# A change to a kernel

A Trainium2 kernel in raw Bass. Each change is traced through the code before it is run; then its result is given, and at the end why.

## The inputs

From the reference program:

~~~python
D_MODEL = 1024
BATCH = 1
SEQ = 2048
DEPTH = 1
DEC_BATCH = 8
DEC_SEQ = 4
PAST_LEN = 8192
PAGE_SIZE = 128
PLE_DIM = 256
EPS = 1e-6
A_HEADS = 4
A_DQK = 128
A_DV = 256
A_QK = A_HEADS * A_DQK
A_WIDTH = A_HEADS * A_DV
CONV_W = 4
CHUNK = 64
FORGET_BIAS = 3.0
B_HEADS = 8
B_KV = 2
B_HD = 128
B_WIDTH = B_HEADS * B_HD
IDX_HEADS = 8
IDX_DIM = 64
TOPK_MAX = 256
Q_BLOCK = 128
IN_SPLITS = (
    ('a_q', A_QK), ('a_k', A_QK), ('a_v', A_WIDTH), ('a_i', A_HEADS), ('a_f', A_HEADS),
    ('a_o', A_WIDTH), ('a_z', A_WIDTH),
    ('b_q', B_WIDTH), ('b_k', B_KV * B_HD), ('b_v', B_KV * B_HD), ('b_iq', IDX_HEADS * IDX_DIM),
    ('b_ik', IDX_DIM), ('b_iw', IDX_HEADS), ('b_z', B_WIDTH),
    ('g_a', D_MODEL), ('g_b', D_MODEL),
)
IN_COLS = sum(n for _, n in IN_SPLITS)
kernel_name = 'hybrid_mlstm_dsa_parallel_decode_step'
~~~

The reference program's inputs, by name, type and shape:

~~~text
x_prompt: float32 [1, 2048, 1024]
x_sample: float32 [8, 4, 1024]
cache_k: float32 [1, 640, 128, 2, 128]
cache_v: float32 [1, 640, 128, 2, 128]
cache_idx_k: float32 [1, 640, 128, 64]
page_table: int32 [8, 64]
state_C: float32 [1, 8, 4, 256, 128]
state_n: float32 [1, 8, 4, 128]
state_m: float32 [1, 8, 4]
state_conv: float32 [1, 8, 3, 1024]
p_prompt: float32 [1, 1, 2048, 256]
p_sample: float32 [1, 8, 4, 256]
w_in: float32 [1, 1024, 9296]
conv_w: float32 [1, 4, 1024]
conv_b: float32 [1, 1024]
if_bias: float32 [1, 8]
norm_a: float32 [1, 1024]
w_a_proj: float32 [1, 1024, 1024]
w_b_proj: float32 [1, 1024, 1024]
w_out: float32 [1, 1024, 1024]
norm_pre: float32 [1, 1024]
norm_post: float32 [1, 1024]
w_ple: float32 [1, 256, 1024]
w_ple_gate: float32 [1, 1024, 1024]
~~~

## The kernel

This version passes the check below. Parts that the changes do not touch are left out, as marked.

~~~python
import math
from contextlib import ExitStack
import concourse.bass as bass
from concourse import mybir
F32 = mybir.dt.float32
BF16 = mybir.dt.bfloat16
I32 = mybir.dt.int32
U32 = mybir.dt.uint32
ALU = mybir.AluOpType
ACT = mybir.ActivationFunctionType
AX_X = mybir.AxisListType.X
P = 128
D = 1024
KT = D // P
SEQ = 2048
NB = SEQ // P
DB, DT = 8, 4
SR = DB * DT
# ... lines 19 to 21 left out
GW = ROWS // G
EPS = 1e-6
AH, DQK, DV = 4, 128, 256
BH, KV, HD = 8, 2, 128
IH, ID = 8, 64
TOPK = 256
PAST = 8192
PAGE = 128
PAGES = PAST // PAGE
POOL = 640
PLE = 256
# ... lines 33 to 36 left out
C_BQ, C_BK, C_IQ, C_IK = 4104, 5128, 5640, 6152
C_BZ, C_GA = 6224, 7248
COLS = 9296
CH = 512
# ... lines 41 to 50 left out
def phase_semaphores(nc, ctx, phase, adopted=()):
# ... lines 52 to 56 left out
    def sem(name):
        taken.append(nc.alloc_semaphore(f"{phase}_{name}"))
        return taken[-1]
# ... lines 60 to 79 left out
        e for (n, g), (before, inside) in turns.items()
        for e in [("norm", t) for t in before] + [("prod", n, g, inside)]]
def transposed_projection_phase(nc, c, d):
    with ExitStack() as ctx:
        sb = lambda name, shape, dt=F32: ctx.enter_context(nc.sbuf_tensor(name, shape, dt))
        sem = phase_semaphores(nc, ctx, "transposed_projection")
# ... lines 86 to 109 left out
        pt = ctx.enter_context(nc.psum_tensor("pt", [P, 3, 512], F32))
        pz = pt[:, 2, 0:256].rearrange("p (x n h) -> p x n h", x=4, n=NB)
        pb = pt[:, 2, 256:384].rearrange("p (x h n) -> p x h n", x=2, h=4)
        w_loaded, ws_loaded = [sem(f"w_loaded{p}") for p in range(2)], sem("small_weights_loaded")
# ... lines 114 to 147 left out
        load_scores, move_candidates, count_pages, begin_take, take, finish_take, finish_places, keep, turn_rows = sample_selection(
            nc, c, d, lambda name, shape, dt=F32: sb("ss_" + name, shape, dt), sem, pt[:, 2, :])
# ... lines 150 to 181 left out
        def _(sp):
            def load(j, p, col):
                sp.wait_ge(group_mm, G * (2 * j + p - 1))
                sp.dma_start(wt[p][:, :, :], w_in[:, :, bass.ds(col, P)]).then_inc(w_loaded[p], 16)
# ... lines 186 to 189 left out
            for p in range(2):
                sp.dma_start(wt[p][:, :, :], w_in[:, :, p * P:(p + 1) * P]).then_inc(w_loaded[p], 16)
# ... lines 192 to 231 left out
            sp.dma_start(d["o_ik_prompt"].rearrange("a b (n q) e -> (a b q) n e", q=P),
                         c["sm"][:, 0:NB, 0:ID]).then_inc(sm_stored, 16)
            sp.dma_start(d["o_ik_sample"].rearrange("a b t e -> (a b t) e"), c["sm"][0:SR, NB, 0:ID]).then_inc(sm_stored, 16)
# ... lines 235 to 257 left out
        def _(pool):
            nc.gpsimd.memset(qs[:, 0:4], float(DQK) ** -0.5).then_inc(qs_set, 1)
# ... lines 260 to 320 left out
        def _(pe):
# ... lines 322 to 328 left out
            def tile(j, p, conv, warm):
                n = 2 * j + p
                pe.wait_ge(w_loaded[p], 16 * j + 16)
# ... lines 332 to 346 left out
                ins = nc.tensor.transpose(pg[:, G - 1, 24 * t:24 * t + 24], sconv[:, t * P:(t + 1) * P], c["ident"][0:24, 0:24])
            ins.then_inc(halo_t, 1)
            for kind, n, *group in starts:
# ... lines 350 to 354 left out
                if g == 0:
                    pe.wait_ge(w_loaded[n], 16)
# ... lines 357 to 372 left out
            pe.wait_ge(w_loaded[0], 16 * NP_CONV + 16)
# ... lines 374 to 377 left out
                ins = nc.tensor.transpose(pt[0:35, t // 4, (t % 4) * P:(t % 4 + 1) * P], raw35[:, t, :], c["ident"][:, :])
# ... lines 379 to 383 left out
                    nc.tensor.transpose(pz[:, x, n, :], src[0:4, n * P:(n + 1) * P], c["ident"][0:4, 0:4])
# ... lines 385 to 430 left out
        def _(act):
# ... lines 432 to 440 left out
            def copies(n):
                for g in range(G):
# ... lines 443 to 445 left out
                    nc.scalar.copy(u[n % 2][:, 3 + g * GW:3 + (g + 1) * GW], pg[:, g, 0:GW]).then_inc(group_out, 1)
# ... lines 447 to 451 left out
            def tile(j, p, conv, warm):
                n = 2 * j + p
                for g in range(G):
# ... lines 455 to 457 left out
                    nc.scalar.copy(u[p][:, g * GW:(g + 1) * GW], pg[:, g, 0:GW]).then_inc(group_out, 1)
# ... lines 459 to 461 left out
            for kind, n, *group in starts:
# ... lines 463 to 471 left out
                nc.scalar.copy(u[n][:, 3 + g * GW:3 + (g + 1) * GW], pg[:, v % G, 0:GW]).then_inc(group_out, 1)
# ... lines 473 to 479 left out
            for g in range(G):
                at = slice(g * GW, (g + 1) * GW)
                act.wait_ge(small_mm, g + 1)
                nc.scalar.copy(ki[0:SMALL_END, at], pg[0:SMALL_END, g, 0:GW]).then_inc(small_out, 1)
                nc.scalar.activation(gi[:, at], pg[ID:ID + 4, g, 0:GW], ACT.Identity, bias=gbias[:, 0:1]).then_inc(small_out, 1)
                nc.scalar.activation(gf[:, at], pg[AF_AT:SMALL, g, 0:GW], ACT.Identity, bias=gbias[:, 1:2]).then_inc(small_out, 1)
# ... lines 486 to 495 left out
            for h in range(2):
                nc.scalar.copy(rows35[:, h * 512:(h + 1) * 512], pt[0:35, h, :]).then_inc(raw_rows, 1)
# ... lines 498 to 504 left out
            for x in range(ITEMS):
                o = out[x % 2]
                for m in range(-1, 7):
                    act.wait_ge(group_mm, product_count(x, m))
                    src = pg[:, (8 * x + m + 1) % G, 0:GW]
                    if m < 0:
                        if x >= 2:
                            act.wait_ge(last_stored[x % 2], 16 * (x // 2))
                        nc.scalar.copy(last[x % 2], src).then_inc(group_out, 1)
# ... lines 514 to 521 left out
                    nc.scalar.copy(dst, src).then_inc(group_out, 1)
        @block.vector
        def _(dve):
# ... lines 525 to 595 left out
            for n in range(NB):
                at = slice(n * P, (n + 1) * P)
                nc.vector.tensor_tensor_scan(bt[:, at], ones[:, :], lf[:, at], 0.0, ALU.mult, ALU.add).then_inc(gate_step, 1)
# ... lines 599 to 602 left out
            nc.vector.tensor_copy(row[:, :, :, :], pz).then_inc(gate_row, 1)
# ... lines 604 to 622 left out
            def token_terms(gp):
                at = 4 * gp
# ... lines 625 to 631 left out
                dve.wait_ge(t_step, at + 1)
# ... lines 633 to 636 left out
                dve.wait_ge(t_step, at + 2)
# ... lines 638 to 654 left out
GATE_PASSES = len(GATE_WIDTHS)
# ... lines 656 to 674 left out
def projection_schedule(blocks):
# ... lines 676 to 678 left out
    steps, now, done, t, at, due = [], 0, [], 0, 0, 0
    for kind, n, m in projection_events():
        steps.append((kind, n, m))
        now += 42 if kind == "row" and n == 0 else weight[kind]
        while t < len(blocks) and now >= due:
# ... lines 684 to 687 left out
            if at == len(index[t]):
                done.append(max([now] + done[-1:]) + 86 * (blocks[t] + 1) + 150)
                t, at = t + 1, 0
# ... lines 691 to 696 left out
    after = dict(zip(order[0::2], order[1::2]))
# ... lines 698 to 704 left out
def row_projection_and_topk_phase(nc, c, d):
    with ExitStack() as ctx:
        sb = lambda name, shape, dt=F32: ctx.enter_context(nc.sbuf_tensor(name, shape, dt))
        turned_stored = c["turned_stored"]
        sem = phase_semaphores(nc, ctx, "row_projection_and_topk", [done for done, _ in turned_stored])
# ... lines 710 to 717 left out
        tc, at = [[None] * GATE_PASSES for _ in range(3)], 0
# ... lines 719 to 748 left out
        def av_room(pair):
            at = 4 * CH * ((pair + 1) % 2)
# ... lines 751 to 758 left out
        pi = ctx.enter_context(nc.psum_tensor("pi", [P, 2, 2, 512], F32))
# ... lines 760 to 837 left out
        def _(pe):
            piece = 0
            for kind, n, *step in tensor_schedule(schedule):
                if kind == "piece":
# ... lines 842 to 846 left out
                    for e in range(2):
                        half = slice(64 * e, 64 * e + 64)
# ... lines 849 to 919 left out
        def _(act):
# ... lines 921 to 930 left out
            for kind, n, *step in schedule:
                if kind == "piece":
# ... lines 933 to 940 left out
                    nc.scalar.activation(relu[piece % 2][:, :, 0:width], pi[:, piece % 2, :, 0:width], ACT.Relu,
                                         scale=float(ID) ** -0.5).then_inc(relu_step, 1)
# ... lines 943 to 952 left out
                if kind == "row":
# ... lines 954 to 957 left out
                    if n:
                        nc.scalar.copy(st_av[:, slot, 0:P], pr[:, b, 0:P]).then_inc(row_out, 1)
                        continue
                    nc.scalar.copy(st_kv[0:rows, slot, :], pr[0:rows, b, :]).then_inc(row_out, 1)
                elif kind == "av":
# ... lines 963 to 972 left out
                    nc.scalar.copy(dst, pr[:, b, :]).then_inc(row_out, 1)
                else:
# ... lines 975 to 985 left out
                    nc.scalar.copy(dst, pr[:, b, 0:GATE_WIDTHS[n % GATE_PASSES]]).then_inc(row_out, 1)
# ... lines 987 to 1169 left out
        self.sem, self.names, self.done = sem, list(names), 0
# ... lines 1171 to 1183 left out
def sample_events():
    at = {}
# ... lines 1186 to 1190 left out
        at[step] = e
# ... lines 1192 to 1228 left out
def prompt_mixing_phase(nc, c, d, first, load_first, inputs, load_inputs, load_memory, early):
    with ExitStack() as ctx:
        sb = lambda name, shape, dt=F32: ctx.enter_context(nc.sbuf_tensor("mix_" + name, shape, dt))
        gates_stored = c["gates_stored"]
        sem = phase_semaphores(nc, ctx, "prompt_mixing", gates_stored)
        ps = lambda name, shape: ctx.enter_context(nc.psum_tensor("mix_" + name, shape, F32))
# ... lines 1235 to 1263 left out
        VW = 4
        pw = [part(weights, "w", 2 * KV, 60) for _ in range(VW)]
# ... lines 1266 to 1318 left out
        def load_decay(eng, i):
            rows = slice(i * P, (i + 1) * P)
            eng.dma_start(gb[i % 2][:, :, :], d["g_scr"][0:1, :, rows].to_broadcast([P, AH, P])).then_inc(g_loaded[i % 2], 16)
# ... lines 1322 to 1327 left out
        def _(sp):
# ... lines 1329 to 1345 left out
            def load_resident(lo, hi):
                at = slice(lo * P, hi * P)
                sp.dma_start(kT[:, :, at], d["qt"][T_BK:T_IQ, :, at].rearrange("k p s -> p k s")).then_inc(k_resident[lo > 0], 16)
# ... lines 1349 to 1380 left out
        def _(pool):
# ... lines 1382 to 1393 left out
            def mask_decay(i):
                p = i % 2
                pool.wait_ge(g_loaded[p], 16 * (i // 2 + 1))
                nc.gpsimd.tensor_tensor(gb[p][:, :, :], gb[p][:, :, :],
                                        c["future"][:, :].unsqueeze(1).to_broadcast([P, AH, P]), ALU.add).then_inc(gb_ready, 1)
            def gather(j):
# ... lines 1400 to 1404 left out
                for half in range(2):
                    pool.indirect_dma_start(out=kvg[j % KS][:, half, :], out_offset=None,
                                            in_=d[cache].rearrange("a n s k e -> (a n s) (k e)"),
                                            in_offset=bass.IndirectOffsetOnAxis(ap=c["rowid"][:, half, r:r + 1], axis=0)
# ... lines 1409 to 1413 left out
            for x in range(VW):
                nc.gpsimd.memset(pw[x][:, :, :], 0.0).then_inc(s_zero, 1)
# ... lines 1416 to 1436 left out
        def _(pe):
# ... lines 1438 to 1480 left out
            for e in events:
# ... lines 1482 to 1527 left out
                elif kind == "Z":
                    pe.wait_ge(sv.sem, sv["xT0"])
                    for kv in range(KV):
                        ins = turn(pb[0:SR, kv * P:(kv + 1) * P], sx[:, kv, TOPK:TOPK + SR], c["ident"][:, :])
                    ins.then_inc(st.sem, st.step("xT1"))
                elif kind == "V":
                    j = SR + i
                    rg, r8 = divmod(i, 8)
                    cols = slice(rg * HD, (rg + 1) * HD)
# ... lines 1537 to 1539 left out
                    if r8 == 0:
                        for kv in range(KV):
                            mm(pb[SR * kv:SR * kv + SR, cols], sxT[0:SR, kv, 2, SR * rg:SR * rg + SR],
                               vn[0:SR, kv * HD:(kv + 1) * HD], start=True, stop=False)
                    pe.wait_ge(v_window, i + 1)
                    for half in range(2):
                        for kv in range(KV):
                            strip = SR * (2 * half + kv)
                            mm(pb[strip:strip + SR, cols], pw[i % VW][:, 2 * half + kv, 28 - 4 * r8:60 - 4 * r8],
                               kvg[j % KS][:, half, kv * HD:(kv + 1) * HD], start=half == 1 and r8 == 0, stop=r8 == 7
# ... lines 1550 to 1555 left out
                elif kind == "M1":
# ... lines 1557 to 1562 left out
                    for hh in range(AH):
                        ins = turn(pg[:, s, hh * P:(hh + 1) * P], aqk[p][:, 1, hh, :], c["ident"][:, :])
# ... lines 1565 to 1578 left out
            for hh in range(AH):
                for x in range(2):
                    turn(slot[:, hh // 2, (hh % 2 * 2 + x) * P:(hh % 2 * 2 + x + 1) * P], cT[:, hh, x * P:(x + 1) * P], c["ident"][:, :])
            turn(pb[0:4, 0:P], cT[:, :, DV], c["ident"][:, :]).then_inc(last_t, 1)
        def copy_group(act, e):
# ... lines 1584 to 1589 left out
            nc.scalar.copy(probT[:, t0:t1, hd % 4, :],
# ... lines 1591 to 1600 left out
        def _(act):
# ... lines 1602 to 1604 left out
            for e in events:
# ... lines 1606 to 1615 left out
                elif kind == "O":
# ... lines 1617 to 1621 left out
                    nc.scalar.copy(oT[n % 2][:, :, :], po[:, :].rearrange("p (g q) -> p g q", g=4)).then_inc(oT_ready, 1)
                elif kind == "K":
# ... lines 1624 to 1626 left out
                    nc.scalar.copy(skT[p], pb[:, :].rearrange("p (k s) -> p k s", k=KV)).then_inc(s_kT, 1)
# ... lines 1628 to 1632 left out
                elif kind == "U" and i == 0:
                    act.wait_ge(v_mm, 4 * SR)
                    nc.scalar.copy(sor, pb[:, :]).then_inc(v_out, 1)
                elif kind == "U":
                    act.wait_ge(st.sem, st["sum"])
                    for kv in range(KV):
                        nc.scalar.copy(soT[:, 4 * kv:4 * kv + 4, :].rearrange("p g (a r) -> p a r g", a=4),
# ... lines 1640 to 1671 left out
            for x in range(2):
                nc.scalar.copy(cout[:, 2 * x:2 * x + 2, :, :],
                               slot[:, x, 0:512].rearrange("p (h x e) -> p h x e", h=2, x=2)).then_inc(last_out, 1)
            nc.scalar.copy(dmat[0:4, 0, 0:P], pb[0:4, 0:P]).then_inc(last_out, 1)
        @block.vector
        def _(dve):
# ... lines 1678 to 1688 left out
            def spread(r):
                if r >= VW:
                    dve.wait_ge(v_mm, 4 * (r - VW + 1))
                nc.vector.tensor_copy(pw[r % VW][:, :, 28:32].rearrange("p (h k) g -> p h k g", h=2),
                                      sxT[:, :, 0:2, 4 * r:4 * r + 4].rearrange("p k h g -> p h k g")).then_inc(v_window, 1)
            for e in events:
# ... lines 1695 to 1724 left out
                elif kind == "K" and i == 0:
# ... lines 1726 to 1729 left out
                    nc.vector.tensor_tensor(pick, c["ident"][:, 0:2 * SR], c["ident"][:, 2 * SR:4 * SR], ALU.add
# ... lines 1731 to 1733 left out
                elif kind == "C":
                    dve.wait_ge(s_score, i + 1)
                    bank = pb[:, :].rearrange("p (k s) -> p k s", k=KV)
                    other = sx[:, :, 0:TOPK] if i else c["sbias"][:, 0:TOPK].unsqueeze(1).to_broadcast([P, KV, TOPK])
# ... lines 1738 to 1742 left out
                elif kind == "W" and i == 0:
                    dve.wait_ge(st.sem, st["new"])
                    nc.vector.tensor_tensor(sx[:, :, TOPK:TOPK + SR], pb[:, 0:KV * SR].rearrange("p (k s) -> p k s", k=KV),
                                            c["sbias"][:, TOPK:TOPK + SR].unsqueeze(1).to_broadcast([P, KV, SR]), ALU.add
# ... lines 1747 to 1763 left out
                elif kind == "Z":
# ... lines 1765 to 1768 left out
                    for r in range(2):
                        spread(r)
                elif kind == "V":
                    if i + 2 < SR:
                        spread(i + 2)
# ... lines 1774 to 1780 left out
                elif kind == "M3":
# ... lines 1782 to 1792 left out
                    for half in range(2):
                        after_slot(dve, ("M3", i, half))
# ... lines 1795 to 1805 left out
                elif kind == "Y":
                    dve.wait_ge(rms_ready, i + 1)
                    link(nc.vector.reciprocal(den[:, 0, :], den[:, 1, :]))
                    link(nc.vector.tensor_tensor(den[:, 0, :], den[:, 0, :], den[:, 2, :], ALU.mult))
                    if i:
                        dve.wait_ge(ya_stored, 16 * i)
                    for hh in range(AH):
                        nc.vector.tensor_scalar(ya[:, hh, :], h[:, hh, 0:DV], den[:, 0, hh:hh + 1], None, ALU.mult
                                                ).then_inc(ya_ready, 1)
GATHERS = DB // 2
SEG_PAGES = PAGES // 4
SEG_PAST = SEG_PAGES * PAGE
# ... lines 1818 to 1834 stand in the diff
        sem = phase_semaphores(nc, ctx, "sample_index_projection")
        NC = C_IK + 72 - C_IQ
        iqd, w2, ik = o["iqd"], o["w2"], o["ik"]
        msel = sb("msel", [P, 2, 32])
        iwc = sb("iwc", [P, GATHERS])
        member = sb("member", [SR, 2 * DT])
        pair = sb("pair", [SR, GATHERS])
        iwx = sb("iwx", [SR, 2, 2, IH, DT])
        x, xs, junk = (sb(n, [SR, D]) for n in ("x", "xs", "junk"))
        stat = sb("stat", [SR, 3])
# ... lines 1845 to 1859 stand in the diff
            sp.dma_start(x[:, :], d["x_sample"].rearrange("b t c -> (b t) c")).then_inc(loaded, 16)
            for q in range(GATHERS):
                sp.dma_start(o["ptab"][:, q:q + 1], d["page_table"][2 * q:2 * q + 2, :].rearrange("b (p a) -> (b p) a", a=1)
                             ).then_inc(ptab_loaded, 16)
            sp.dma_start(gcol[:, :], d["norm_pre"].rearrange("a (t p) -> (a p) t", p=P)).then_inc(loaded, 16)
            w_in = d["w_in"].rearrange("a (k p) n -> (a p) k n", p=P)
            for half in range(2):
                ks = slice(half * KT // 2, (half + 1) * KT // 2)
                sp.dma_start(w[:, ks, :], w_in[:, ks, C_IQ:C_IQ + NC]).then_inc(w_loaded, 16)
        @block.gpsimd
        def _(pool):
            nc.gpsimd.memset(c["ident"][:, :], 0.0).then_inc(ident_step, 1)
            pool.wait_ge(ident_step, 1)
# ... lines 1873 to 1882 stand in the diff
            nc.scalar.activation(junk[:, :], x[:, :], ACT.Square, accum_out=stat[:, 0:1]).then_inc(squared, 1)
# ... lines 1884 to 1896 stand in the diff
            nc.vector.tensor_scalar(xs[:, :], x[:, :], stat[:, 2:3], None, ALU.mult).then_inc(scaled, 1)
            dve.wait_ge(turned, 1)
            dve.wait_ge(loaded, 32)
            nc.vector.tensor_tensor(xT[:, :, :], px[:, :, :], gcol[:, :].unsqueeze(2).to_broadcast([P, KT, SR]), ALU.mult
                                    ).then_inc(xT_ready, 1)
            id32 = c["ident"][0:SR, 0:SR].rearrange("p (q m) -> p q m", q=GATHERS)
            dve.wait_ge(ident_step, 2)
            dve.wait_ge(zeroed, 1)
            nc.vector.reduce_sum(member[:, :], id32.rearrange("p q m -> p m q"), AX_X).then_inc(chosen, 1)
            nc.vector.reduce_sum(pair[:, :], id32, AX_X).then_inc(chosen, 1)
            for b in range(2):
                for e in range(2):
                    lo = 64 * b + 32 * e
# ... lines 1910 to 1927 stand in the diff
            for q in range(GATHERS):
                nc.vector.tensor_scalar(w2[:, q, :, :], msel[:, :, :], iwc[:, q:q + 1], float(IH) ** -0.5,
                                        ALU.mult, ALU.mult).then_inc(operands, 1)
        @block.tensor
        def _(pe):
            pe.wait_ge(ident_step, 2)
            pe.wait_ge(scaled, 1)
            for k in range(KT):
                ins = nc.tensor.transpose(px[:, k, :], xs[:, k * P:(k + 1) * P], c["ident"][0:SR, 0:SR])
# ... lines 1937 to 1950 stand in the diff
def sample_index_phase(nc, c, d, o):
    with ExitStack() as ctx:
        sb = lambda name, shape, dt=F32: ctx.enter_context(nc.sbuf_tensor("si_" + name, shape, dt))
        sem = phase_semaphores(nc, ctx, "sample_index")
        ps = lambda name, shape: ctx.enter_context(nc.psum_tensor("si_" + name, shape, F32))
        pages, paged = [o["pages0"], o["pages1"]], o["paged"]
        iqd, w2, ik = o["iqd"], o["w2"], o["ik"]
        keys = [sb(f"keys{p}", [P, 8, P]) for p in range(2)]
        relu = [sb(f"relu{p}", [P, 512]) for p in range(2)]
        rnew = [sb(f"rnew{p}", [P, DT]) for p in range(2)]
        score = [sb(f"score{p}", [64, PAST // 2 + DT]) for p in range(2)]
        later = sb("later", [2 * DT, 2, DT])
# ... lines 1963 to 1967 left out
        stored, zeroed = [sem(f"score_stored{p}") for p in range(2)], sem("zeroed")
# ... lines 1969 to 1973 left out
        NG = PAGE // 2 // 8
        UNITS_OF_PAGES = NG * GATHERS
        NEW_HEADS, NEW_TOTAL = (1, 3), 5
        def copy_keys(eng, copy, half, n):
# ... lines 1978 to 1980 left out
            copy(keys[n % 2][:, 4 * half:4 * half + 4, :],
                 pt[:, half, :].rearrange("p (k s) -> p k s", k=4)).then_inc(keys_out[half], 1)
        def copy_scores(eng, copy, e, n):
            q, g = n // NG, n % NG
# ... lines 1985 to 1987 left out
            dst = score[q % 2][:, 0:PAST // 2].rearrange("r (p k) -> r k p", k=PAGE)[:, 16 * g + e:16 * g + 16:2, :]
            copy(dst, p2[64 * e:64 * e + 64, n % 2, 0:256].rearrange("r (k p) -> r k p", k=8)).then_inc(score_out[e], 1)
        block = ctx.enter_context(nc.Block())
        @block.sync
        def _(sp):
            load_norm_operands(sp, c, d, norm_loaded)
            for q in range(GATHERS):
                for e in range(2):
                    sp.wait_ge(score_out[e], NG * (q + 1))
                sp.wait_ge(new_out, q + 1)
                for s in range(4):
                    lo, width = s % 2 * SEG_PAST, SEG if s == 3 else SEG_PAST
                    sp.dma_start(d["ss_scr"][s, 2 * DT * q:2 * DT * (q + 1), 0:width],
                                 score[q % 2][32 * (s // 2):32 * (s // 2) + 2 * DT, lo:lo + width]).then_inc(stored[q % 2], 16)
            for p in range(2):
                sp.wait_ge(stored[p], 16 * 4 * GATHERS // 2)
# ... lines 2004 to 2010 stand in the diff
            pool.wait_ge(zeroed, 3)
            nc.gpsimd.affine_select(out=later[:, :, :], in_=later[:, :, :], compare_op=ALU.is_ge, fill=HIDDEN, base=0,
                                    pattern=[[-DT, 2], [-1, DT]], channel_multiplier=1).then_inc(zeroed, 1)
            pool.wait_ge(zeroed, 4)
            nc.gpsimd.affine_select(out=later[:, 1, :], in_=later[:, 1, :], compare_op=ALU.is_ge, fill=0.0, base=-DT,
                                    pattern=[[0, DT]], channel_multiplier=1).then_inc(zeroed, 1)
            pool.wait_ge(zeroed, 5)
            nc.gpsimd.tensor_tensor(later[:, 0, :], later[:, 0, :], later[:, 1, :], ALU.add).then_inc(zeroed, 1)
            for q in range(2, GATHERS):
                pool.wait_ge(pages_t, NG * (q - 1))
                gather_pages(pool, d, o, q)
        @block.tensor
        def _(pe):
            def new_heads(q, b):
                n = 2 * q + b
                if n:
                    pe.wait_ge(new_relu, n)
                nc.tensor.matmul(pn[0:32, 0:DT], iqd[0:64, n, 0, :, :].rearrange("p h t -> p (h t)"),
                                 ik[:, n * DT:(n + 1) * DT], start=True, stop=True).then_inc(new_mm, 1)
            def new_total(q):
                pe.wait_ge(new_relu, 2 * q + 2)
                if q:
                    pe.wait_ge(new_out, q)
# ... lines 2034 to 2041 stand in the diff
                    for k in range(4):
                        kp = 8 * g + 4 * half + k
                        ins = nc.tensor.transpose(pt[:, half, k * P:(k + 1) * P], pages[q % 2][:, kp * P:(kp + 1) * P],
                                                  c["ident"][:, :])
                ins.then_inc(pages_t, 1)
            def heads(n):
                q = n // NG
                for e in range(2):
                    pe.wait_ge(keys_out[e], n + 1)
                for b in range(2):
                    if n >= 2:
                        pe.wait_ge(relu_ready[b], n - 1)
                    nc.tensor.matmul(p1[64 * b:64 * b + 64, n % 2, :], iqd[:, 2 * q + b, :, :, :].rearrange("p e h t -> p (e h t)"),
                                     keys[n % 2][:, :, 64 * b:64 * b + 64], start=True, stop=True).then_inc(heads_mm, 1)
            def total(n):
                q = n // NG
# ... lines 2058 to 2062 left out
                for e in range(2):
                    for half in range(2):
                        strip = 64 * e + 32 * half
                        pages = relu[n % 2][:, :].rearrange("r (k p) -> r k p", k=8)[:, :, 32 * half:32 * half + 32]
                        nc.tensor.matmul(p2[strip:strip + 32, n % 2, 0:256], w2[:, q, e, :], pages,
                                         start=True, stop=True).then_inc(sum_mm, 1)
            turn(0)
            for n in range(UNITS_OF_PAGES):
                q, g = divmod(n, NG)
# ... lines 2072 to 2080 left out
        def _(act):
            act.wait_ge(zeroed, 6)
            copy_keys(act, nc.scalar.copy, 0, 0)
            for n in range(UNITS_OF_PAGES):
                q, g = divmod(n, NG)
# ... lines 2086 to 2088 left out
                nc.scalar.activation(relu[n % 2][0:64, :], p1[0:64, n % 2, :], ACT.Relu, scale=float(ID) ** -0.5
                                     ).then_inc(relu_ready[0], 1)
                if n + 1 < UNITS_OF_PAGES:
                    copy_keys(act, nc.scalar.copy, 0, n + 1)
                copy_scores(act, nc.scalar.copy, 0, n)
                if g in NEW_HEADS:
# ... lines 2095 to 2098 left out
                    nc.scalar.activation(rnew[q % 2][64 * b:64 * b + 32, :], pn[0:32, 0:DT], ACT.Relu,
                                         scale=float(ID) ** -0.5).then_inc(new_relu, 1)
        @block.vector
        def _(dve):
            dve.wait_ge(zeroed, 6)
            copy_keys(dve, nc.vector.tensor_copy, 1, 0)
            for n in range(UNITS_OF_PAGES):
                q, g = divmod(n, NG)
# ... lines 2107 to 2109 left out
                nc.vector.tensor_scalar(relu[n % 2][64:128, :], p1[64:128, n % 2, :], float(ID) ** -0.5, 0.0,
# ... lines 2111 to 2118 left out
ONE = 64
def sample_selection(nc, c, d, sb, sem, bank):
    score = sb("score", [P, SEG])
    val = sb("val", [P, TOPK])
    idx = sb("idx", [P, TOPK], U32)
# ... lines 2124 to 2128 left out
    pint = sb("pint", [P, 2, TOPK], I32)
    pfl = sb("pfl", [P, 2, TOPK])
    ptab = sb("ptab", [P, SEG_PAGES], I32)
# ... lines 2132 to 2148 left out
    def load(sp):
        sp.dma_start(score[:, 0:SEG_PAST], d["ss_scr"][:, :, 0:SEG_PAST].rearrange("s r k -> (s r) k")).then_inc(loaded, 16)
        sp.dma_start(score[3 * SR:P, SEG_PAST:SEG], d["ss_scr"][3, :, SEG_PAST:SEG]).then_inc(loaded, 16)
        for s in range(4):
            sp.dma_start(ptab[SR * s:SR * (s + 1), :],
                         d["page_table"][:, SEG_PAGES * s:SEG_PAGES * (s + 1)].unsqueeze(1).to_broadcast([DB, DT, SEG_PAGES])
# ... lines 2155 to 2163 left out
    def begin(dve):
        nc.vector.memset(score[0:3 * SR, SEG_PAST:SEG], HIDDEN)
        nc.vector.memset(ptf[:, SEG_PAGES:SEG_PAGES + 1], float(POOL))
# ... lines 2167 to 2169 left out
        link(nc.vector.tensor_copy(ptf[:, 0:SEG_PAGES], ptab[:, :]))
# ... lines 2171 to 2176 left out
    def finish(dve, middle, between):
        place = idx[:, :].bitcast(I32)
        nc.vector.tensor_scalar(pint[:, 0, :], place, 7, None, ALU.arith_shift_right)
        link(nc.vector.tensor_scalar(pint[:, 1, :], place, PAGE - 1, None, ALU.bitwise_and))
        link(nc.vector.tensor_copy(pfl[:, :, :], pint[:, :, :]))
        shape = [P, ONE, SEG_PAGES + 1]
        for q in range(TOPK // ONE):
            cols = slice(ONE * q, ONE * q + ONE)
            link(nc.vector.tensor_tensor(one[:, :, :], pfl[:, 0, cols].unsqueeze(2).to_broadcast(shape),
                                         iota[:, :].unsqueeze(1).to_broadcast(shape), ALU.is_equal))
            link(nc.vector.tensor_tensor(one[:, :, :], one[:, :, :], ptf[:, :].unsqueeze(1).to_broadcast(shape), ALU.mult))
            link(nc.vector.reduce_sum(page[:, cols], one[:, :, :], AX_X))
        link(nc.vector.tensor_scalar(pfl[:, 1, :], pfl[:, 1, :], 1.0, None, ALU.add))
        nc.vector.scalar_tensor_tensor(idf[:, :], page[:, :], float(PAGE), pfl[:, 1, :], ALU.mult, ALU.add).then_inc(merged_ready, 1)
# ... lines 2191 to 2199 left out
    def places(dve):
# ... lines 2201 to 2205 left out
        link(nc.vector.scalar_tensor_tensor(phys, pos[:, :], float(POOL * PAGE), pos[:, :], ALU.is_lt, ALU.mult))
        nc.vector.tensor_scalar(bias[:, 0:TOPK], pos[:, :], float(POOL * PAGE), NEG, ALU.is_ge, ALU.mult)
        for t in range(DT):
            link(nc.vector.tensor_scalar(junk[:, :], pos[:, :], float(POOL * PAGE + t), None, ALU.is_equal, ALU.max,
                                         accum_out=seln[:, t:t + 1]))
        link(nc.vector.reduce_sum(bm[:, :], c["ident"][0:SR, 0:SR].rearrange("p (b t) -> p b t", t=DT), AX_X))
        bnew = bias[:, TOPK:TOPK + SR].rearrange("p (b t) -> p b t", t=DT)
        link(nc.vector.tensor_tensor(bnew, bm[:, :].unsqueeze(2).to_broadcast([SR, DB, DT]),
                                     seln[:, :].unsqueeze(1).to_broadcast([SR, DB, DT]), ALU.mult))
        link(nc.vector.tensor_scalar(bnew, bnew, -1.0, -NEG, ALU.add, ALU.mult))
        nc.vector.tensor_copy(expand[:, :, :], c["ident"][0:SR, 0:SR].unsqueeze(2).to_broadcast([SR, SR, 4])
# ... lines 2217 to 2221 left out
    def turn(pe):
        pe.wait_ge(select_done, 1)
        for a in range(2):
            ins = nc.tensor.transpose(bank[:, a * SR:(a + 1) * SR], phys[:, a * P:(a + 1) * P], c["ident"][0:SR, 0:SR])
# ... lines 2226 to 2230 left out
def sample_memory_inputs(nc, c, d, ctx):
    sb = lambda name, shape, dt=F32: ctx.enter_context(nc.sbuf_tensor("sm_" + name, shape, dt))
    sem = phase_semaphores(nc, ctx, "sample_memory_inputs")
# ... lines 2234 to 2241 left out
    def load(sp):
# ... lines 2243 to 2246 left out
        for b in range(DB):
            rows = slice(DT * b, DT * b + DT)
            sp.dma_start(m0r[rows, :], d["state_m"][0, b:b + 1, :].to_broadcast([DT, AH])).then_inc(loaded, 16)
            sp.dma_start(nr[rows, :, :].rearrange("p h e -> p (h e)"),
                         d["state_n"][0, b:b + 1].rearrange("b h e -> b (h e)").to_broadcast([DT, AH * P])).then_inc(loaded, 16)
# ... lines 2252 to 2255 left out
def sample_memory_phase(nc, c, d, inputs, first, early):
    with ExitStack() as ctx:
        sb = lambda name, shape, dt=F32: ctx.enter_context(nc.sbuf_tensor("sm_" + name, shape, dt))
        mixed_stored = c["mixed_stored"]
        sem = phase_semaphores(nc, ctx, "sample_memory", [done for done, _ in mixed_stored])
        ps = lambda name, shape: ctx.enter_context(nc.psum_tensor("sm_" + name, shape, F32))
# ... lines 2262 to 2290 left out
        pi = ps("pi", [P, 2, 512])
# ... lines 2292 to 2294 left out
        stored = nc.alloc_semaphore("sample_memory_stored")
# ... lines 2296 to 2309 left out
        block = ctx.enter_context(nc.Block())
# ... lines 2311 to 2364 left out
        def _(dve):
# ... lines 2366 to 2374 left out
            for b in range(DB):
                cols = slice(DT * b, DT * b + DT)
                ins = nc.vector.tensor_copy(qz[:, :, b, cols], qk[:, 0, :, cols])
            step(ins, "qz")
            for b in range(DB):
                cols = slice(DT * b, DT * b + DT)
# ... lines 2381 to 2383 left out
            for b in range(DB):
                cols = slice(DT * b, DT * b + DT)
# ... lines 2386 to 2421 left out
            def update(n):
                hh, x, half = n // 4, n // 2 % 2, n % 2
# ... lines 2424 to 2462 left out
        def _(act):
# ... lines 2464 to 2498 left out
            for n in range(AH * DB):
# ... lines 2500 to 2502 left out
                nc.scalar.copy(cT[n % 2][:, :, :], pc[n % 2][:, 0:2 * P].rearrange("p (x e) -> p x e", x=2)).then_inc(c_out, 1)
# ... lines 2504 to 2525 left out
        def _(pe):
# ... lines 2527 to 2529 left out
                    ins = nc.tensor.transpose(pa[0:SR, 4 * x:4 * x + 4], src[:, :], c["ident"][0:4, 0:4])
# ... lines 2531 to 2541 left out
                    nc.tensor.matmul(o, c["ident"][0:SR, 0:SR], fut[:, :, :].rearrange("p b t -> p (b t)"), start=False, stop=True)
# ... lines 2543 to 2548 left out
                        ins = nc.tensor.transpose(pn[0:SR, x, hh * P:(hh + 1) * P], qk[:, 1 - x, hh, :], c["ident"][:, :])
                ins.then_inc(t.sem, t.step("kq"))
            def spread():
# ... lines 2552 to 2567 left out
                    ins = nc.tensor.transpose(pc[n % 2][:, x * P:(x + 1) * P], C[:, n % DB, n // DB, x, :], c["ident"][:, :])
                ins.then_inc(c_turned, 1)
            def update(u):
                hh, x, half = u // 4, u // 2 % 2, u % 2
# ... lines 2572 to 2599 left out
    sem = phase_semaphores(nc, ctx, "first_weights")
# ... lines 2601 to 2648 left out
PW = 2 * P
# ... lines 2650 to 2679 left out
    kind, _, j = entry
# ... lines 2681 to 2685 left out
def output_phase(nc, c, d, first, early):
    with ExitStack() as ctx:
        sb = lambda name, shape, dt=F32: ctx.enter_context(nc.sbuf_tensor("out_" + name, shape, dt))
        sem = phase_semaphores(nc, ctx, "output", [c["memory_stored"][0]])
# ... lines 2690 to 2710 left out
        xT = sb("xT", [P, KT, PW])
# ... lines 2712 to 2723 left out
        at = [0]
# ... lines 2725 to 2791 left out
        def _(sp):
# ... lines 2793 to 2849 left out
            sp.dma_start(npost[:, :], d["norm_post"][0:1, :].to_broadcast([P, D])).then_inc(npost_loaded, 16)
# ... lines 2851 to 2854 left out
            for c4 in range(4):
                strip, cols = slice(SR * c4, SR * c4 + SR), slice(PLE * c4, PLE * (c4 + 1))
                sp.dma_start(xs[strip, :], d["x_sample"].rearrange("b t c -> (b t) c")[:, cols]).then_inc(sample_loaded, 16)
                sp.dma_start(npost_s[strip, :], d["norm_post"][0:1, cols].to_broadcast([SR, PLE])).then_inc(sample_loaded, 16)
# ... lines 2859 to 2953 left out
        def _(pe):
# ... lines 2955 to 2997 left out
            def strips(v, lhs, w, wt):
                for k in range(KT):
                    for c4 in range(4):
                        cols = slice(PLE * (c4 % 2), PLE * (c4 % 2 + 1))
# ... lines 3002 to 3073 left out
                        ins = nc.tensor.transpose(bank(v)[:, k * P:(k + 1) * P], xs[:, k * P:(k + 1) * P], c["ident"][:, :])
# ... lines 3075 to 3085 left out
        def _(act):
# ... lines 3087 to 3111 left out
            for kind, e, *more in events:
# ... lines 3113 to 3120 left out
                elif kind == "prod":
                    j, = more
                    if j == 0:
# ... lines 3124 to 3126 left out
                        nc.scalar.copy(cc[e % 2][:, 0, 0:TG], U[PRODUCTS * e % 4 // 2][:, PRODUCTS * e % 2, 0:TG]).then_inc(first_out, 1)
# ... lines 3128 to 3192 left out
        def _(dve):
# ... lines 3194 to 3277 left out
            ident = lambda c4: c["ident"][:, SR * c4:SR * c4 + SR]
            nc.vector.tensor_tensor(gsum[:, 0:SR], ident(0), ident(1), ALU.add).then_inc(sum_ready, 1)
            nc.vector.tensor_tensor(gsum[:, SR:2 * SR], ident(2), ident(3), ALU.add).then_inc(sum_ready, 1)
# ... lines 3281 to 3307 left out
            for v, (kind, q, j) in enumerate(entries):
                src = bank(v)
                if evacuations((kind, q, j))[0] == "dve":
# ... lines 3311 to 3319 left out
                    elif kind == "L":
                        i, h = divmod(j, 2)
                        half = gate_rows[:, i, h * 512:(h + 1) * 512]
                        dve.wait_ge(sig_ready, 2 * q + i + 1)
                        nc.vector.tensor_tensor(half, src, half, ALU.mult).then_inc(evac_dve, 1)
# ... lines 3325 to 3363 left out
def program(nc, d):
    allocate(nc, d)
    with ExitStack() as top:
        top.enter_context(nc.allow_non_contiguous_dma(reason="a few small vectors are loaded by column"))
        c = {}
        def sb(name, shape, dt=F32):
            c[name] = top.enter_context(nc.sbuf_tensor(name, shape, dt))
        sb("ident", [P, P])
# ... lines 3372 to 3374 left out
        with ExitStack() as proj:
# ... lines 3376 to 3379 left out
            with ExitStack() as index:
                operands = sample_index_operands(nc, index)
# ... lines 3382 to 3391 left out
        def sbt(name, shape, dt=F32, ctx=top):
# ... lines 3393 to 3429 left out
    for name, shape in OUTS:
# ... lines 3431 to 3434 left out
~~~

## The check

Each version is built for the chip and then run in the instruction-level simulator with its race detector on. The run must end, and the outputs must be finite and agree with the reference within bounds. A version can fail by a data race, a semaphore race, a deadlock, NaN or inf, wrong values, a read of memory that it has not written, or a refusal by the build. The simulator fills memory that was never written with NaN and refuses most reads of bytes that still belong to an earlier tile. The race detector takes semaphore waits and drains, with what follows from them, as order. Queue order serves between TensorE's matmuls and transposes, except in the row-tile case below; on another engine it does not order a compute instruction's write after an earlier compute instruction's read, whatever the distance. It also counts as data races, when nothing orders them, two engines on one PSUM bank and 32-partition quadrant, reads included; two matmuls from different row tiles of one tiling mode into one bank and quadrant; and two Pool instructions in which different Q7 cores both read or both write the same 16 partitions, the cores being counted from each operand's start partition. A wait on an engine's compute instruction covers its earlier compute instructions. Most reads of SBUF or PSUM bytes last written under another tensor's name are refused, padding included.

## Change 1, to the kernel above

~~~diff
--- before.py
+++ after.py
@@ -1818,17 +1818,19 @@
 SEG = SEG_PAST + DT
 def sample_index_operands(nc, ctx):
     o = {}
-    for name, shape, dt in (("pages0", [P, PAGE * ID], F32), ("pages1", [P, PAGE * ID], F32), ("ptab", [P, GATHERS], I32),
+    for name, shape, dt in (("pages0", [P, PAGE * ID], F32), ("pages1", [P, PAGE * ID], F32), ("ptab", [P, GATHERS], I32), ("halves", [P, 2, GATHERS], U32),
                             ("iqd", [P, DB, 2, IH, DT], F32), ("w2", [P, GATHERS, 2, 32], F32), ("ik", [ID, SR], F32)):
         o[name] = ctx.enter_context(nc.sbuf_tensor("si_" + name, shape, dt))
     sem = phase_semaphores(nc, ctx, "sample_index_operands")
-    o["paged"] = [sem(f"paged{p}") for p in range(2)]
+    o["paged"] = [[sem(f"paged{p}_{half}") for half in range(2)] for p in range(2)]
     return o
 def gather_pages(pool, d, o, q):
-    return pool.indirect_dma_start(out=o[f"pages{q % 2}"][:, :], out_offset=None,
-                                   in_=d["cache_idx_k"].rearrange("a n s e -> (a n) (s e)"),
-                                   in_offset=bass.IndirectOffsetOnAxis(ap=o["ptab"][:, q:q + 1].bitcast(U32), axis=0)
-                                   ).then_inc(o["paged"][q % 2], 16)
+    for half in range(2):
+        at = slice(half * PAGE * ID // 2, (half + 1) * PAGE * ID // 2)
+        pool.indirect_dma_start(out=o[f"pages{q % 2}"][:, at], out_offset=None,
+                                in_=d["cache_idx_k"].rearrange("a n (x s) e -> (a n x) (s e)", x=2),
+                                in_offset=bass.IndirectOffsetOnAxis(ap=o["halves"][:, half, q:q + 1], axis=0)
+                                ).then_inc(o["paged"][q % 2][half], 16)
 def sample_index_projection_phase(nc, c, d, o):
     with ExitStack() as ctx:
         sb = lambda name, shape, dt=F32: ctx.enter_context(nc.sbuf_tensor("sp_" + name, shape, dt))
@@ -1845,15 +1847,20 @@
         gcol = sb("gcol", [P, KT])
         xT = sb("xT", [P, KT, SR])
         w = sb("w", [P, KT, NC])
+        zq, zk = sb("zq", [P, P]), sb("zk", [SR, ID + IH])
         px = ctx.enter_context(nc.psum_tensor("sp_px", [P, KT, SR], F32))
-        pq = ctx.enter_context(nc.psum_tensor("sp_pq", [P, 5, SR], F32))
-        pw = ctx.enter_context(nc.psum_tensor("sp_pw", [SR, IH], F32))
+        pz = ctx.enter_context(nc.psum_tensor("sp_pz", [P, P], F32))
+        pk = ctx.enter_context(nc.psum_tensor("sp_pk", [SR, ID + IH], F32))
+        pq = ctx.enter_context(nc.psum_tensor("sp_pq", [P, 4, SR], F32))
+        pi = ctx.enter_context(nc.psum_tensor("sp_pi", [ID, SR], F32))
         pwc = ctx.enter_context(nc.psum_tensor("sp_pwc", [P, GATHERS], F32))
         loaded, w_loaded, ident_step, eps_set = sem("loaded"), sem("w_loaded"), sem("ident_step"), sem("eps_set")
         squared, rooted, rstd_ready, scaled = sem("squared"), sem("rooted"), sem("rstd_ready"), sem("scaled")
         turned, xT_ready, multiplied = sem("turned"), sem("xT_ready"), sem("multiplied")
         ptab_loaded, zeroed, chosen, spread, spread_mm, operands = (
             sem(n) for n in ("ptab_loaded", "zeroed", "chosen", "spread", "spread_mm", "operands"))
+        zq_out, zk_out, q_turned, k_turned = sem("zq_out"), sem("zk_out"), sem("q_turned"), sem("k_turned")
+        halved = sem("halved")
         block = ctx.enter_context(nc.Block())
         @block.sync
         def _(sp):
@@ -1873,10 +1880,10 @@
             nc.gpsimd.affine_select(out=c["ident"][:, :], in_=c["ident"][:, :], compare_op=ALU.not_equal,
                                     fill=1.0, base=0, pattern=[[-1, P]], channel_multiplier=1).then_inc(ident_step, 1)
             nc.gpsimd.memset(msel[:, :, :], 0.0).then_inc(zeroed, 1)
-            pool.wait_ge(ptab_loaded, 16 * GATHERS)
-            pool.wait_ge(w_loaded, 32)
-            gather_pages(pool, d, o, 0)
             nc.gpsimd.memset(iqd[:, :, :, :, :], 0.0).then_inc(zeroed, 1)
+            pool.wait_ge(halved, 2)
+            for q in range(2):
+                gather_pages(pool, d, o, q)
         @block.scalar
         def _(act):
             act.wait_ge(loaded, 32)
@@ -1884,13 +1891,19 @@
             act.wait_ge(squared, 1)
             act.wait_ge(eps_set, 1)
             nc.scalar.activation(stat[:, 1:2], stat[:, 0:1], ACT.Sqrt, scale=1.0 / D, bias=c["eps"][0:SR, 0:1]).then_inc(rooted, 1)
-            act.wait_ge(operands, 3)
+            act.wait_ge(multiplied, 1)
+            nc.scalar.copy(zq[:, :], pz[:, :]).then_inc(zq_out, 1)
+            act.wait_ge(q_turned, 1)
+            act.wait_ge(zeroed, 2)
             for e in range(2):
                 nc.scalar.copy(iqd[64:128, :, 1, e:IH:2, :].rearrange("p b h t -> p h b t"),
                                pq[64 * e:64 * e + 64, 0:4, :].rearrange("p h (b t) -> p h b t", t=DT)).then_inc(operands, 1)
         @block.vector
         def _(dve):
             nc.vector.memset(c["eps"][:, :], EPS).then_inc(eps_set, 1)
+            dve.wait_ge(ptab_loaded, 16 * GATHERS)
+            for half in range(2):
+                nc.vector.tensor_scalar(o["halves"][:, half, :], o["ptab"][:, :], 2.0, float(half), ALU.mult, ALU.add).then_inc(halved, 1)
             dve.wait_ge(rooted, 1)
             nc.vector.reciprocal(stat[:, 2:3], stat[:, 1:2]).then_inc(rstd_ready, 1)
             dve.wait_ge(rstd_ready, 1)
@@ -1910,18 +1923,21 @@
                     nc.vector.reduce_sum(msel[lo:lo + 32, e, DT * b:DT * b + DT],
                                          c["ident"][lo:lo + 32, lo:lo + 32].rearrange("p (h t) -> p t h", t=DT),
                                          AX_X).then_inc(chosen, 1)
-            dve.wait_ge(multiplied, 1)
+            dve.wait_ge(multiplied, 2)
+            nc.vector.tensor_copy(zk[:, :], pk[:, :]).then_inc(zk_out, 1)
+            dve.wait_ge(zk_out, 1)
+            dve.wait_ge(chosen, 6)
+            for b in range(2):
+                nc.vector.tensor_tensor(iwx[:, b, :, :, :], zk[:, ID:ID + IH].unsqueeze(1).unsqueeze(3).to_broadcast([SR, 2, IH, DT]),
+                                        member[:, DT * b:DT * b + DT].unsqueeze(1).unsqueeze(2).to_broadcast([SR, 2, IH, DT]),
+                                        ALU.mult).then_inc(spread, 1)
+            dve.wait_ge(q_turned, 1)
             dve.wait_ge(zeroed, 2)
             for e in range(2):
                 nc.vector.tensor_copy(iqd[0:64, :, 0, e:IH:2, :].rearrange("p b h t -> p h b t"),
                                       pq[64 * e:64 * e + 64, 0:4, :].rearrange("p h (b t) -> p h b t", t=DT)).then_inc(operands, 1)
-            nc.vector.tensor_copy(ik[:, :], pq[0:ID, 4, :]).then_inc(operands, 1)
-            dve.wait_ge(multiplied, 2)
-            dve.wait_ge(chosen, 6)
-            for b in range(2):
-                nc.vector.tensor_tensor(iwx[:, b, :, :, :], pw[:, :].unsqueeze(1).unsqueeze(3).to_broadcast([SR, 2, IH, DT]),
-                                        member[:, DT * b:DT * b + DT].unsqueeze(1).unsqueeze(2).to_broadcast([SR, 2, IH, DT]),
-                                        ALU.mult).then_inc(spread, 1)
+            dve.wait_ge(k_turned, 1)
+            nc.vector.tensor_copy(ik[:, :], pi[:, :]).then_inc(operands, 1)
             dve.wait_ge(spread_mm, 1)
             nc.vector.tensor_copy(iwc[:, :], pwc[:, :]).then_inc(spread, 1)
             dve.wait_ge(spread, 3)
@@ -1937,14 +1953,18 @@
             ins.then_inc(turned, 1)
             pe.wait_ge(xT_ready, 1)
             pe.wait_ge(w_loaded, 32)
-            for t, cols in enumerate((P, P, P, P, ID)):
-                for k in range(KT):
-                    ins = nc.tensor.matmul(pq[0:cols, t, :], w[:, k, t * P:t * P + cols], xT[:, k, :],
+            for k in range(KT):
+                for t in range(4):
+                    ins = nc.tensor.matmul(pz[SR * t:SR * t + SR, :], xT[:, k, :], w[:, k, t * P:(t + 1) * P],
                                            start=k == 0, stop=k == KT - 1)
             ins.then_inc(multiplied, 1)
             for k in range(KT):
-                ins = nc.tensor.matmul(pw[:, :], xT[:, k, :], w[:, k, NC - IH:NC], start=k == 0, stop=k == KT - 1)
+                ins = nc.tensor.matmul(pk[:, :], xT[:, k, :], w[:, k, 4 * P:NC], start=k == 0, stop=k == KT - 1)
             ins.then_inc(multiplied, 1)
+            pe.wait_ge(zq_out, 1)
+            nc.tensor.transpose(pq[:, :, :].rearrange("p t s -> p (t s)"), zq[:, :], c["ident"][:, :]).then_inc(q_turned, 1)
+            pe.wait_ge(zk_out, 1)
+            nc.tensor.transpose(pi[:, :], zk[:, 0:ID], c["ident"][0:SR, 0:SR]).then_inc(k_turned, 1)
             pe.wait_ge(spread, 2)
             nc.tensor.matmul(pwc[:, :], iwx[:, :, :, :, :].rearrange("p b e h t -> p (b e h t)"), pair[:, :],
                              start=True, stop=True).then_inc(spread_mm, 1)
@@ -2004,7 +2024,6 @@
             sp.wait_ge(norm_loaded, 16 * (XTS + 2))
         @block.gpsimd
         def _(pool):
-            gather_pages(pool, d, o, 1)
             for p in range(2):
                 nc.gpsimd.memset(rnew[p][:, :], 0.0).then_inc(zeroed, 1)
             nc.gpsimd.memset(later[:, :, :], 0.0).then_inc(zeroed, 1)
@@ -2034,8 +2053,8 @@
                 nc.tensor.matmul(pn2[0:32, 0:DT], w2[:, q, 0, :], rnew[q % 2][:, :], start=True, stop=True).then_inc(new_sum, 1)
             def turn(n):
                 q, g = divmod(n, NG)
-                if g == 0:
-                    pe.wait_ge(paged[q % 2], 16 * (q // 2 + 1))
+                if g % (NG // 2) == 0:
+                    pe.wait_ge(paged[q % 2][g // (NG // 2)], 16 * (q // 2 + 1))
                 for half in range(2):
                     if n:
                         pe.wait_ge(keys_out[half], n)
~~~

### Trace

1. The diff, hunk by hunk.
 - `sample_index_operands`: new `halves` [P, 2, 4] U32; `paged` becomes a 2x2 list of semaphores.
 - `gather_pages`: two indirect DMAs per q, each 4096 columns of `pages{q%2}`, indexed by `halves`.
 - Projection allocations: SBUF `zq`, `zk`; PSUM `pz`, `pk`, `pq` (now 4 columns of 32), `pi`; `pw` removed; five new semaphores.
 - Pool: both memsets come first, then `wait_ge(halved, 2)`, then gathers for q = 0 and 1. The waits on `ptab_loaded` and `w_loaded` go.
 - ACT: `wait_ge(operands, 3)` removed; `zq` copy added; waits on `q_turned` and `zeroed`.
 - DVE, early: computes `halves`. DVE, later: `zk` copy, `iwx` from `zk`, the `iqd` copies, `ik` from `pi`.
 - PE: products with xT stationary into `pz` and `pk`, then two transposes.
 - Next phase: the Pool gather of q = 1 removed; `turn` waits per half of the pages.

2. Gather indices. Is `halves` right and written before it is read? `o["ptab"][:, :], 2.0, float(half), ALU.mult, ALU.add` gives 2*page + half, at most 2*639 + 1 = 1279, exact in fp32. The view `"a n (x s) e -> (a n x) (s e)"` with x=2 has rows of 64*64 = 4096 elements, and row 2*page + half is that half page. DVE waits `ptab_loaded` at 64, and the four DMAs add 16 each. Pool waits `halved` 2. Each byte of `halves` is written under its own name before any gather, and the later q = 2, 3 gathers follow on the same Pool stream. Nothing rewrites it.

3. The split wait in `turn`. NG = 128/2/8 = 8. At g = 0 the wait is on `paged[q%2][0]`, at g = 4 on `[1]`. Group g reads kp from 8g to 8g+7, columns kp*128: g = 3 ends at column 4096, g = 4 starts there. The halves match. Values: q = 0 and 1 need 16, q = 2 and 3 need 32. For q = 2 Pool first waits `pages_t` 8, which is after all eight turns of q = 0, so each slot has one DMA per semaphore in flight. The last trip, q = 3, waits `pages_t` 16. This closes.

4. Moved gather for q = 1. `pages1` and its semaphores belong to `o`, which is allocated before the projection phase, so the earlier issue has its storage. The Pool memsets of `msel` and `iqd` are of separate tensors and each gives one `zeroed`; the DVE wait of 1 is met by the first in order, the wait of 2 by both.

5. PSUM space. Six tensors are live in the phase. The old code let DVE read `pq` after `multiplied` 1 while PE wrote `pw`, which the check would count as a conflict in a shared bank, so each tensor takes its own bank. Six of eight are used.

6. PE products. For k = 0, t = 0..3 writes `pz[0:32]`, `[32:64]`, `[64:96]`, `[96:128]` with start. The Trainium skill's PSUM page says the start flag clears bits over the bank in the quadrants written only, so four interleaved groups in four quadrants do not clear each other. K is 128 throughout, so no row tiles differ. At k = 7 all stop. `pk` takes columns 512 to 583: 64 key columns and 8 weight columns, as `NC` = 6152 + 72 - 5640 = 584. Layout: pz[32t+s, c]; its transpose gives pq[c, 32t+s], which is what the copies expect. `zk[:, 0:ID]` turned with the 32x32 identity gives `pi` [64, 32]. The values agree.

7. Deadlock check. PE gives `multiplied` 1 and 2 without new waits; ACT then gives `zq_out`, DVE `zk_out`; PE gives `q_turned` and `k_turned`; DVE gives `spread` 1 and 2 before its wait on `q_turned`. No cycle appears.

8. Banks `pz` and `pk`. ACT reads `pz` after `multiplied` 1 while PE writes `pk`: different banks. DVE reads `pk` after `multiplied` 2. PE's later transposes go to `pq` and `pi`. No conflict here.

9. Bank `pq`. Who reads it, and in which order? The removed line `act.wait_ge(operands, 3)` held ACT until DVE had made its two `iqd` copies and the `ik` copy, that is, until DVE had finished with `pq`. Now ACT runs `act.wait_ge(q_turned, 1)`, `act.wait_ge(zeroed, 2)`, then reads `pq[64 * e:64 * e + 64, 0:4, :]` for e = 0, 1. DVE runs `dve.wait_ge(q_turned, 1)`, `dve.wait_ge(zeroed, 2)`, then reads the same slices.
 For e = 0 both read partitions 0-63, quadrants 0 and 1; for e = 1 both read 64-127.
 Could another wait order them? ACT's remaining waits, on `loaded`, `squared`, `eps_set` and `multiplied`, come from no DVE instruction near the copies; ACT waits on no `operands` and no `spread`. DVE's waits before its copies include `multiplied` 2, `zk_out` 1 (its own), `chosen` 6, `q_turned` and `zeroed`: the latest ACT work that reaches DVE this way is the `zq` copy, which precedes ACT's `pq` reads. Afterwards DVE waits on `k_turned`, `spread_mm` and `spread`, none raised by ACT's copies.
 So the pairs are unordered. The Trainium skill's PSUM page says ScalarE and VectorE reads of one bank and quadrant collide, reads included, and the check counts that as a data race. The writes into `iqd` are to partitions 0-63 and 64-127 and do not overlap, so only the bank is at issue.

10. Remaining places. `ik` reads `pi` from DVE alone after `k_turned`. `iwx` now reads SBUF `zk`, ordered by `zk_out`. SBUF growth is under 1 KiB per partition. Nothing else stands out.

11. Weighing. Indices, waits per half and values hold; the one fault is the lost order between the ACT and DVE reads of bank `pq`. It needs no particular schedule, since no chain of semaphores joins the two pairs of copies. The forecast is a PSUM bank conflict reported as a data race.

Verdict before the run: it fails with a data race (chance of passing: 4 in 100).

### Result

The version failed with a data race.

~~~text
PsumBankConflict: PSUM bank conflict (core 0): DVE READ(sp_pq) and the earlier Activation READ(sp_pq) both use PSUM bank 3, partitions 0-31, and nothing orders them: the earlier instruction is Activation instruction #4 and engine DVE is only synchronized with Activation instructions through #3.
Prior Instruction I-93 : ACT TensorCopy wait:S[sample_index_projection_zeroed]>=2 out=[dt.float32@si_iqd_set+32800:[[512, 64], [8, 4], [64, 8], [1, 4]]] in=[dt.float32@sp_pq_set:[[128, 64], [1, 128]]]  update:S[sample_index_projection_operands]++1
Current Instruction I-124 : DVE TensorCopy wait:S[sample_index_projection_zeroed]>=2 out=[dt.float32@si_iqd_set:[[512, 64], [8, 4], [64, 8], [1, 4]]] in=[dt.float32@sp_pq_set:[[128, 64], [1, 128]]]  update:S[sample_index_projection_operands]++1
~~~

## Trying a fix

Step 9 found this fault. Activation instruction #4, I-93, is ACT's `e = 0` copy, and I-124 is DVE's; both read `sp_pq` in bank 3. DVE knows ACT only through #3, likely the `zq` copy. ACT must again wait for DVE's two `iqd` copies, counted by `operands`.

~~~diff
--- before.py
+++ after.py
@@ -1896,4 +1896,5 @@
             act.wait_ge(q_turned, 1)
             act.wait_ge(zeroed, 2)
+            act.wait_ge(operands, 2)
             for e in range(2):
                 nc.scalar.copy(iqd[64:128, :, 1, e:IH:2, :].rearrange("p b h t -> p h b t"),
~~~

Only DVE's two `iqd` copies can raise `operands` to 2 before ACT passes, so all four reads of `pq` become ordered. The later DVE increments follow the counted ones, and ACT's own follow its wait. DVE needs only the earlier `zq` copy from ACT, through PE, so no cycle forms. The remaining risk is a second fault in the next phase or in the gathers that this one hid. Chance of passing: 89 in 100.

The patched version passed the check.

The run confirms that ACT's wait at 2 on `operands` orders the four `pq` reads, and that the first failure hid no second fault that the check can see; the patched version was not run on a chip. It cures the fault and gives up the overlap of ACT's first copy with DVE's second, which use different quadrants. The forecast's "DVE needs only the earlier `zq` copy from ACT" is false: `dve.wait_ge(rooted, 1)` needs ACT's Sqrt too.

## Why change 1 failed

Reads count as well as writes: the check names two engines on one PSUM bank and quadrant, reads included. By the Trainium skill's PSUM page overlapping ScalarE and VectorE reads there raise `PSUM_COLLISION` and mostly return wrong data. In the starting kernel `act.wait_ge(operands, 3)` kept them apart. A chip would be harmed whenever ACT's and DVE's copies of the same `e` overlap in time, which nothing prevents (not run).

The trace in hindsight. Step 9 decided the case: it named the deleted `act.wait_ge(operands, 3)` and searched both engines' waits for another order. Step 5's one bank for each tensor fits the report, with `sp_pq` as the fourth of six PSUM tensors. The patched version keeps the split gathers, the per-half `paged` waits, the four-quadrant products and the two transposes of steps 2 to 8, so the check's pass settles those together for the simulator, though no run tested any of them alone.

To carry over. When a change deletes a wait on one of two engines that access the same PSUM bank and quadrant, check what else orders their accesses: a shared wait on the producer releases both at once, and two reads that overlap there collide too.
